# A change to a kernel

A Trainium2 kernel in Tile for eight cores. Each change is traced through the code before it is run; then its result is given, and at the end why.

## The inputs

From the reference program:

~~~python
D_MODEL = 1024
BATCH = 1
SEQ = 256
DEPTH = 1
HEAD_DIM = 64
N_Q_HEADS = D_MODEL // HEAD_DIM
N_KV_HEADS = N_Q_HEADS // 4
Q_PER_KV = N_Q_HEADS // N_KV_HEADS
ATTN_WIDTH = N_Q_HEADS * HEAD_DIM
KV_WIDTH = N_KV_HEADS * HEAD_DIM
WINDOW = 128
ATTN_BLOCK = 128
ROPE_THETA = 10000.0
CONV_WIDTH = D_MODEL
CONV_KERNEL = 3
N_BRANCH = 2
IN_WIDTH = ATTN_WIDTH + 2 * KV_WIDTH + 3 * CONV_WIDTH + N_BRANCH * D_MODEL
N_EXPERTS = 32
TOP_K = 4
D_FF = D_MODEL
SWIGLU_LIMIT = 7.0
SWIGLU_ALPHA = 1.702
MOE_BLOCK = 128
RMS_EPS = 1e-5
kernel_name = "hybrid_swa_shortconv_moe_block"
_drawn_inputs = setup_float32
def setup_float32(seed: int = 0) -> dict:
    key = jax.random.key(0)
    ks = jax.random.split(key, 20)
    f32 = jnp.float32
    nrm = lambda k, shape, s: jax.random.normal(k, shape, f32) * s
    L = DEPTH
    return {
        "x": nrm(ks[0], (BATCH, SEQ, D_MODEL), 1.0),
        "g_mix": 1.0 + nrm(ks[1], (L, D_MODEL), 0.02),
        "w_in": nrm(ks[2], (L, D_MODEL, IN_WIDTH), D_MODEL ** -0.5),
        "b_in": nrm(ks[3], (L, IN_WIDTH), 0.02),
        "sinks": nrm(ks[4], (L, N_Q_HEADS), 0.5),
        "w_conv": nrm(ks[5], (L, CONV_KERNEL, CONV_WIDTH), CONV_KERNEL ** -0.5),
        "w_attn_o": nrm(ks[6], (L, ATTN_WIDTH, D_MODEL), ATTN_WIDTH ** -0.5),
        "w_conv_o": nrm(ks[7], (L, CONV_WIDTH, D_MODEL), CONV_WIDTH ** -0.5),
        "w_out": nrm(ks[8], (L, D_MODEL, D_MODEL), D_MODEL ** -0.5),
        "g_ffn": 1.0 + nrm(ks[9], (L, D_MODEL), 0.02),
        "w_router": nrm(ks[10], (L, D_MODEL, N_EXPERTS), D_MODEL ** -0.5),
        "b_router": nrm(ks[11], (L, N_EXPERTS), 0.01),
        "w_gate": nrm(ks[12], (L, N_EXPERTS, D_MODEL, D_FF), D_MODEL ** -0.5),
        "b_gate": nrm(ks[13], (L, N_EXPERTS, D_FF), 0.02),
        "w_up": nrm(ks[14], (L, N_EXPERTS, D_MODEL, D_FF), D_MODEL ** -0.5),
        "b_up": nrm(ks[15], (L, N_EXPERTS, D_FF), 0.02),
        "w_down": nrm(ks[16], (L, N_EXPERTS, D_FF, D_MODEL), D_FF ** -0.5),
        "b_down": nrm(ks[17], (L, N_EXPERTS, D_MODEL), 0.02),
        "g_final": 1.0 + nrm(ks[18], (D_MODEL,), 0.02),
    }
def setup_float32(seed=0):
    import zlib
    import numpy as np
    out = dict(_drawn_inputs(seed))
    spreads = {}
    factors = {'sinks': 4.911, 'b_gate': 6.776, 'b_up': 8.0, 'b_down': 6.53, 'g_final': 2.902}
    for name, (base, spread) in spreads.items():
        noise = np.random.default_rng([zlib.crc32(name.encode()), seed]).standard_normal(out[name].shape)
        drawn = base * np.exp(spread * noise) if base else spread * noise
        out[name] = __import__('jax').numpy.asarray(drawn.astype(out[name].dtype))
    for name, factor in factors.items():
        out[name] = (out[name] * factor).astype(out[name].dtype)
    return out
def setup_inputs():
    return {k: jnp.asarray(v).astype(jnp.bfloat16) for k, v in setup_float32(0).items()}
~~~

## The kernel

This version passes the check below. Parts that the changes do not touch are left out, as marked.

~~~python
import math
import ml_dtypes
import numpy as np
from concourse import bass, mybir
from concourse.replica_groups import get_hbm_peer
ALL = ("core_a", "core_b", "hbm")
GROUPS = [list(range(8))]
BF = mybir.dt.bfloat16
F32 = mybir.dt.float32
OP = mybir.AluOpType
ACT = mybir.ActivationFunctionType
AX = mybir.AxisListType
CAP = 64
MORE = 256 - CAP
NWARM = 18
NCH = 4
CW = 1024 // NCH
def input_shard_spec():
    return {
        "sinks": (None, ALL),
        "w_conv": (None, None, ALL),
        "w_attn_o": (None, None, ALL),
        "w_conv_o": (None, None, ALL),
        "w_out": (None, None, ALL),
        "w_router": (None, ALL, None),
        "w_gate": (None, ALL, None, None),
        "b_gate": (None, ALL, None),
        "w_up": (None, ALL, None, None),
        "b_up": (None, ALL, None),
        "w_down": (None, ALL, None, None),
        "b_down": (None, ALL, None),
    }
def rope_tables():
    inv = 10000.0 ** (-np.arange(32, dtype=np.float32) / 32)
    ang = np.arange(256, dtype=np.float32)[None, :] * inv[:, None].astype(np.float32)
    return np.concatenate([np.cos(ang), np.sin(ang)], axis=1).astype(ml_dtypes.bfloat16)
def kernel(tc, ins, outs):
    nc = tc.nc
    sync = mybir.DependencyInfo(mybir.DependencyClass.Sync, mybir.DependencyReason.DATA)
    pid_s = nc.sync.partition_id()
    pid_v = nc.vector.partition_id()
    kvh = pid_s // 2
    with (
        tc.sbuf_pool(name="wts", bufs=1) as wp,
        tc.sbuf_pool(name="cst", bufs=1) as cp,
# ... lines 46 to 48 left out
    ):
        n_ps = [0]
        def psum(shape, dt=F32):
            n_ps[0] += 1
            return pp.tile(shape, dt, name=f"ps{n_ps[0]}", tag="ps")
        x = ap.tile([128, 2, 1024], BF, name="x", tag="x4")
        nc.sync.dma_start(out=x[:, 0, :], in_=ins["x"][0, 0:128, :])
        nc.scalar.dma_start(out=x[:, 1, :], in_=ins["x"][0, 128:256, :])
        gT = cp.tile([128, 8], BF, name="gT")
        nc.scalar.dma_start(out=gT[:], in_=ins["g_mix"][0].rearrange("(p o) -> p o", p=128))
        w_in = ins["w_in"][0].rearrange("(p o) f -> p o f", o=8)
        b_in = ins["b_in"]
        def slot(name, shape, dt, tag):
            return wp.tile(shape, dt, name=name, tag=tag)
        mrk = cp.tile([1, 2], F32, name="mrk")
        half_s = (pid_s % 2) * 4
        pair_s = pid_s // 2
        def wseg(off, dst, n=256):
            nc.sync.dma_start(out=dst, in_=w_in[:, bass.ds(half_s, 4), bass.ds(off, n)])
            return dst
        s0 = slot("wqcc", [128, 2, 4, 256], BF, "w_gate30")
        s1 = slot("wcxcb", [128, 2, 4, 256], BF, "w_gate31")
        s2 = slot("wgagc", [128, 2, 4, 256], BF, "w_gate32")
        s3 = slot("wkv", [128, 4, 192], BF, "w_gate33")
        wq = wseg(pair_s * 256, s0[:, 0])
        wk0 = wseg(pair_s * 64 + 1024, s3[:, :, 64:128], 64)
        wv = wseg(pair_s * 64 + 1280, s3[:, :, 128:192], 64)
        tab32 = cp.tile([32, 512], BF, name="tab32")
        nc.scalar.dma_start(out=tab32[:], in_=nc.inline_tensor(rope_tables(), name="rope")[:, :])
        wcc = wseg(pair_s * 256 + 2560, s0[:, 1])
        wcx = wseg(pair_s * 256 + 3584, s1[:, 0])
        wcb = wseg(pair_s * 256 + 1536, s1[:, 1])
        wga = wseg(pair_s * 256 + 4608, s2[:, 0])
        wgc = wseg(pair_s * 256 + 5632, s2[:, 1])
        snk = cp.tile([1, 2], BF, name="snk")
        nc.sync.dma_start(out=snk[:], in_=ins["sinks"][0].unsqueeze(0))
        wc3 = cp.tile([3, 128], BF, name="wc3")
        nc.sync.dma_start(out=wc3[:], in_=ins["w_conv"][0])
        s4 = slot("waoco", [128, 2, 8, 128], BF, "w_up30")
        wao, wco = s4[:, 0], s4[:, 1]
        nc.sync.dma_start(out=wco, in_=ins["w_conv_o"][0].rearrange("(p o) f -> p o f", p=128))
        nc.sync.dma_start(out=wao, in_=ins["w_attn_o"][0].rearrange("(p o) f -> p o f", p=128))
        wou = wp.tile([128, 8, 128], BF, name="wou")
        nc.sync.dma_start(out=wou[:], in_=ins["w_out"][0].rearrange("(p o) f -> p o f", p=128))
        one = cp.tile([128, 128], F32, name="one")
        nc.vector.memset(one[:], 1.0)
        mhalf = cp.tile([128, 2], F32, name="mhalf")
        nc.vector.memset(mhalf[:], -0.5)
        onesb = cp.tile([128, 256], BF, name="onesb")
        nc.vector.memset(onesb[:], 1.0)
        zero = cp.tile([128, 128], F32, name="zero")
        nc.vector.memset(zero[:], 0.0)
        warm = cp.tile([128, 512], BF, name="warm")
        nc.vector.memset(warm[:], 0.0)
        atl = cp.tile([128, 2], F32, name="atl")
        nc.scalar.activation(atl[:], mhalf[:], ACT.Exp)
        ident = cp.tile([128, 128], BF, name="ident")
        nc.gpsimd.affine_select(ident[:], one[:], pattern=[[-1, 128]], compare_op=OP.is_equal, fill=0.0, base=0, channel_multiplier=1)
        mask = cp.tile([128, 2, 128], BF, name="mask")
        nc.gpsimd.affine_select(mask[:, 0, :], zero[:], pattern=[[1, 128]], compare_op=OP.is_ge, fill=-1e9, base=-1, channel_multiplier=-1)
        nc.gpsimd.affine_select(mask[:, 1, :], zero[:], pattern=[[-1, 128]], compare_op=OP.is_ge, fill=-1e9, base=0, channel_multiplier=1)
        ltri = cp.tile([128, 128], BF, name="ltri")
        nc.gpsimd.affine_select(ltri[:], one[:], pattern=[[1, 128]], compare_op=OP.is_ge, fill=0.0, base=-1, channel_multiplier=-1)
        iot = cp.tile([128, CAP], F32, name="iot")
        nc.gpsimd.iota(iot[:], pattern=[[1, CAP]], base=0, channel_multiplier=0, allow_small_or_imprecise_dtypes=True)
        i32c = cp.tile([128, 32], F32, name="i32c")
        last_iota = nc.gpsimd.iota(i32c[:], pattern=[[1, 32]], base=0, channel_multiplier=0, allow_small_or_imprecise_dtypes=True)
        for st in ("e1", "e2", "c", "o"):
            tc.hold_ready_signals(GROUPS, last_iota.ins, stream=st)
        def keep_warm(n, after=()):
            pw_ = psum([128, 512])
            for _ in range(n):
                w_ = nc.tensor.matmul(pw_[:], warm[:, 0:128], warm[:], start=True, stop=True)
                for i in after:
                    tc.add_manual_dep(w_.ins, i.ins.name, sync, reason="keep warm")
        keep_warm(NWARM)
        sel4 = cp.tile([32, 4, 32], BF, name="sel4")
        nc.vector.tensor_copy(sel4[:], ident[0:32, 0:32].unsqueeze(1).to_broadcast([32, 4, 32]))
        pst0 = psum([128, 512])
        nc.tensor.matmul(pst0[:], sel4[:].rearrange("p a b -> p (a b)"), tab32[:], start=True, stop=True)
        tab = cp.tile([128, 512], BF, name="tab")
        nc.scalar.activation(tab[:], pst0[:], ACT.Copy)
        cos, sin = tab[:, 0:256], tab[:, 256:512]
        ss1 = ap.tile([128, 2], F32, name="ss1")
        junk = slot("junk", [128, 1024], BF, "w_gate22")
        junkv = slot("junkv", [128, 1024], BF, "w_gate23")
        nc.scalar.activation(junk[:], x[:, 0, :], ACT.Square, accum_out=ss1[:, 0:1])
        nc.vector.scalar_tensor_tensor(junkv[:], x[:, 1, :], 1.0, x[:, 1, :], OP.mult, OP.mult, accum_out=ss1[:, 1:2])
        ms1 = ap.tile([128, 2], F32, name="ms1")
        rs1 = ap.tile([128, 2], F32, name="rs1")
        half_v = (pid_v % 2) * 4
        gTf = cp.tile([128, 4], F32, name="gTf")
        nc.vector.tensor_copy(gTf[:], gT[:, bass.ds(half_v, 4)])
        hn = slot("hn", [128, 2, 4, 128], BF, "w_gate20")
        hT = slot("hT", [128, 4, 256], BF, "w_up31")
        nc.vector.tensor_scalar(ms1[:], ss1[:], 1.0 / 1024.0, 1e-5, OP.mult, OP.add)
        pw1 = nc.gpsimd.tensor_tensor(rs1[:], ms1[:], mhalf[:], OP.pow)
        pid_g = nc.gpsimd.partition_id()
        kva = pid_g // 2
        brow = cp.tile([7, 128], BF, name="brow")
        bv = cp.tile([1, 64], BF, name="bv")
        with tc.issue_after(pw1.ins):
            nc.gpsimd.dma_start(out=brow[0:1, :], in_=b_in[:, bass.ds(pid_g * 128, 128)])
            nc.gpsimd.dma_start(out=brow[1:2, 0:64], in_=b_in[:, bass.ds(kva * 64 + 1024, 64)])
            nc.gpsimd.dma_start(out=brow[1:2, 64:128], in_=b_in[:, bass.ds(kva * 64 + 1024, 64)])
            nc.gpsimd.dma_start(
                out=brow[2:7, :],
                in_=b_in[:, 1536:].rearrange("a (s f) -> (a s) f", f=1024)[:, bass.ds(pid_g * 128, 128)],
            )
            nc.gpsimd.dma_start(out=bv[:], in_=b_in[:, bass.ds(kva * 64 + 1280, 64)])
        for t in range(2):
            nc.vector.tensor_scalar(
                hn[:, t].rearrange("k o p -> k p o"),
                x[:, t, :].rearrange("k (p o) -> k p o", o=8)[:, :, bass.ds(half_v, 4)],
                rs1[:, t : t + 1],
                None,
                OP.mult,
            )
            ps = psum([128, 4, 128], BF)
            for o in range(4):
                nc.tensor.transpose(ps[:, o, :], hn[:, t, o, :], ident[:])
            tt = slice(t * 128, (t + 1) * 128)
            if t == 0:
                nc.vector.tensor_tensor(hT[:, :, tt], ps[:], gTf[:].unsqueeze(2).to_broadcast([128, 4, 128]), OP.mult)
            else:
                for o in range(4):
                    nc.scalar.activation(hT[:, o, tt], ps[:, o, :], ACT.Copy, scale=gTf[:, o : o + 1])
        stream = []
        small = []
        nosync = mybir.DependencyInfo(mybir.DependencyClass.NoSync, mybir.DependencyReason.DATA)
        def bulk(t, src, after=(), split_last=False):
            n = src.shape[1] // 2
            parts = [slice(0, n), slice(n, 2 * n)]
            if split_last:
                cuts = [0, 2, 4, 5, 6, 8]
                parts = [slice(a, b) for a, b in zip(cuts, cuts[1:])]
            for part in parts:
                d = nc.sync.dma_start(out=t[:, part], in_=src[:, part])
                if part.start % n:
                    continue
                for w in after:
                    tc.add_manual_dep(d.ins, w.ins.name, nosync, reason="slot order")
                if len(stream) >= 4:
                    tc.add_manual_dep(d.ins, stream[-4].ins.name, sync, reason="pace")
                stream.append(d)
                if len(stream) % 2 and len(stream) > 4 and small:
                    dst, src2 = small.pop(0)
                    nc.sync.dma_start(out=dst, in_=src2)
        wg, wu, wd = {}, {}, {}
        def load_gate_up(e, nm, dst, after=()):
            src = ins[nm][0, e].rearrange("(p o) f -> p o f", p=128)
            for h in range(4):
                t = slot(f"{nm}{e}{h}", [128, 2, 1024], BF, f"{nm}{e}{h}")
                bulk(t, src[:, 2 * h : 2 * h + 2, :], after)
                dst[e, h] = t
        def load_down(c):
            for e in range(4):
                t = slot(f"w_down{e}{c}", [128, 8, CW], BF, f"{('w_gate', 'w_up')[c % 2]}{c // 2}{e}")
                src = ins["w_down"][0, e].rearrange("(f p) d -> p f d", p=128)[:, :, c * CW : (c + 1) * CW]
                bulk(t, src, split_last=(c == NCH - 1 and e == 3))
                wd[e, c] = t
        gfw = cp.tile([1, 1024], BF, name="gfw")
        gfo = cp.tile([1, 128], BF, name="gfo")
        wr = cp.tile([128, 32], BF, name="wr")
        brt = cp.tile([16, 32], BF, name="brt")
        bgr = cp.tile([32, 2, 128], BF, name="bgr")
        bdn = cp.tile([4, 1024], BF, name="bdn")
        gfr = cp.tile([1, 1024], BF, name="gfr")
        small += [
            (gfw[:], ins["g_ffn"][:]),
            (gfo[:], ins["g_ffn"][:, bass.ds(pid_s * 128, 128)]),
            (wr[:], ins["w_router"][0]),
            (brt[:], ins["b_router"][0].partition_broadcast(16)),
            (bgr[:, 0, :], ins["b_gate"][0].rearrange("e (f m) -> (e f) m", m=128)),
            (bgr[:, 1, :], ins["b_up"][0].rearrange("e (f m) -> (e f) m", m=128)),
            (bdn[:], ins["b_down"][0]),
            (gfr[:], ins["g_final"][:].unsqueeze(0)),
        ]
        for e in range(2):
            load_gate_up(e, "w_gate", wg)
            load_gate_up(e, "w_up", wu)
        def exchange(name, every, mine, **pat):
            with tc.collective(replica_groups=GROUPS, shared_outs=[every], sems=1, stream=name) as cc:
                (recv,) = cc.sems
                inc = cc.remote_dma_broadcast_einops(every, mine, remote_sem=recv, **pat)
                cc.wait_inc(recv, inc, acquire=[every])
        pid_t = nc.tensor.partition_id()
        own_t = (pid_t % 2) * 128
        peer_t = 128 - own_t
        nc.vector.tensor_copy(s3[:, :, 0:64], wk0)
        selkk = cp.tile([64, 128], BF, name="selkk")
        for j in range(2):
            nc.vector.tensor_copy(selkk[:, 64 * j : 64 * j + 64], ident[0:64, 0:64])
        snd = slot("snd", [128, 7, 256], BF, "w_up33")
        rcv = slot("rcv", [128, 7, 256], BF, "w_up32")
        n_ev = [0]
        def peer_part(k, w, dyn=True):
            ps = psum([128, 256])
            for o in range(4):
                nc.tensor.matmul(ps[:], w[:, o, bass.ds(peer_t, 128)] if dyn else w[:, o, :], hT[:, o, :], start=(o == 0), stop=(o == 3))
            n_ev[0] += 1
            if n_ev[0] % 2:
                nc.scalar.activation(snd[:, k, :], ps[:], ACT.Copy)
            else:
                nc.vector.tensor_copy(snd[:, k, :], ps[:])
        def send(name, ks):
            sl = slice(ks[0], ks[-1] + 1)
            with tc.collective(replica_groups=GROUPS, shared_outs=[rcv[:, sl]], sems=1, stream=name) as cc:
                for arm in tc.SwitchCoreId([mybir.EngineType.Pool], n=128):
                    p = get_hbm_peer(arm.pa)
                    cc.remote_dma(
                        rcv[:, sl], snd[:, sl], remote_sem=cc.sems[0], pid=p.peer_pid, routing_id=p.peer_routing_id, dma_engine_mask=p.peer_dma_mask
                    )
                cc.wait_inc(cc.sems[0], bin(p.peer_dma_mask).count("1"), acquire=[rcv[:, sl]])
        peer_part(0, wq)
        peer_part(1, s3[:, :, 64:192], dyn=False)
        send("e1", [0, 1])
        for k, w in ((2, wcc), (3, wcx), (4, wcb), (5, wga), (6, wgc)):
            peer_part(k, w)
        send("e2", [2, 3, 4, 5, 6])
        mark = nc.gpsimd.memset(mrk[:], 0.0)
        tc.keep_in_program_order(mark)
        for st in ("mg", "lg", "x2", "pk", "rn"):
            tc.hold_ready_signals(GROUPS, mark.ins, stream=st)
        psb0 = psum([128, 8], BF)
        nc.tensor.transpose(psb0[:, 0:7], brow[:], ident[0:7, 0:7])
        bc = cp.tile([128, 7], F32, name="bc")
        nc.vector.tensor_copy(bc[:], psb0[:, 0:7])
        bch = cp.tile([128, 2], F32, name="bch")
        nc.vector.tensor_scalar(bch[:], bc[:, 5:7], 0.5, None, OP.mult)
        def proj(w, k):
            ps = psum([128, 256])
            for o in range(4):
                nc.tensor.matmul(ps[:], w[:, o, bass.ds(own_t, 128)], hT[:, o, :], start=(o == 0), stop=False)
            nc.tensor.matmul(ps[:], ident[:], rcv[:, k, :], start=False, stop=True)
            return ps
        def proj_k():
            ps = psum([128, 256])
            for o in range(4):
                nc.tensor.matmul(ps[:], s3[:, o, 0:128], hT[:, o, :], start=(o == 0), stop=False)
            nc.tensor.matmul(ps[:], selkk[:], rcv[0:64, 1, :], start=False, stop=True)
            return ps
        rot = cp.tile([128, 2, 2, 32], BF, name="rot")
        idv = ident[:].rearrange("p (h j d) -> p h j d", h=2, j=2)
        nc.vector.tensor_scalar(rot[:, :, 0, :], idv[:, :, 1, :], -1.0, None, OP.mult)
        nc.vector.tensor_copy(rot[:, :, 1, :], idv[:, :, 0, :])
        rot = rot[:].rearrange("p h j d -> p (h j d)")
        qk = []
        qkp = slot("qkp", [128, 4, 256], BF, "w_gate21")
        rpp = slot("rpp", [128, 4, 256], F32, "w_gate22")
        for j in range(2):
            ps = proj_k() if j else proj(wq, 0)
            raw, r = qkp[:, 2 * j], qkp[:, 2 * j + 1]
            a, b = rpp[:, 2 * j], rpp[:, 2 * j + 1]
            nc.scalar.activation(raw, ps[:], ACT.Identity, bias=bc[:, j : j + 1])
            pr = psum([128, 256])
            nc.tensor.matmul(pr[:], rot, raw, start=True, stop=True)
            nc.vector.scalar_tensor_tensor(a, ps[:], bc[:, j : j + 1], cos, OP.add, OP.mult)
            nc.vector.tensor_tensor(b, pr[:], sin, OP.mult)
# ... lines 308 to 310 left out
        v = ap.tile([128, 2, 64], BF, name="v")
        psv = psum([128, 2, 64])
        for t in range(2):
            tt = slice(t * 128, (t + 1) * 128)
            for o in range(4):
                nc.tensor.matmul(psv[:, t, :], hT[:, o, tt], s3[:, o, 128:192], start=(o == 0), stop=False)
            nc.tensor.matmul(psv[:, t, :], rcv[64:128, 1, tt], ident[64:128, 64:128], start=False, stop=False)
            nc.tensor.matmul(psv[:, t, :], onesb[0:1, 0:128], bv[:], start=False, stop=True)
        nc.scalar.activation(v[:], psv[:], ACT.Copy)
        pw = psum([128, 4], BF)
        nc.tensor.transpose(pw[:, 0:3], wc3[:], ident[0:3, 0:3])
        wcv = cp.tile([128, 3], F32, name="wcv")
        nc.vector.tensor_copy(wcv[:], pw[:, 0:3])
        sk = cp.tile([128, 2], F32, name="sk")
        psk = psum([128, 2])
        nc.tensor.matmul(psk[:], onesb[0:1, 0:128], snk[:], start=True, stop=True)
        nc.vector.tensor_copy(sk[:], psk[:])
        cvp = slot("cvp", [128, 4, 256], F32, "w_up21")
        cc_sb = cvp[:, 0]
        psc = proj(wcc, 2)
        nc.scalar.activation(cc_sb, psc[:], ACT.Identity, bias=bc[:, 3:4])
        sc = []
        mx = ap.tile([128, 2, 2], F32, name="mx")
        for h in range(2):
            s = psum([128, 3, 128])
            pb = slice(64 * h, 64 * h + 64)
            nc.tensor.matmul(s[:, 0, :], ident[:], mask[:, 1, :], start=True, stop=False)
            nc.tensor.matmul(s[:, 0, :], qT[pb, 0:128], kT[pb, 0:128], start=False, stop=True)
            nc.tensor.matmul(s[:, 1:3, :], ident[:], mask[:], start=True, stop=False)
            nc.tensor.matmul(s[:, 1:3, :], qT[pb, 128:256], kT[pb, :], start=False, stop=True)
            nc.vector.tensor_reduce(mx[:, h, 0:1], s[:, 0, :], axis=AX.X, op=OP.max)
            nc.vector.tensor_reduce(mx[:, h, 1:2], s[:, 1:3, :], axis=AX.XY, op=OP.max)
            sc.append(s)
        m = ap.tile([128, 2, 2], F32, name="m")
        skb = sk[:].unsqueeze(2).to_broadcast([128, 2, 2])
        nc.vector.scalar_tensor_tensor(m[:], mx[:], 0.125, skb, OP.mult, OP.max)
        nm_ = ap.tile([128, 2, 2], F32, name="nm")
        nc.vector.tensor_scalar(nm_[:], m[:], -1.0, None, OP.mult)
        esd = ap.tile([128, 2, 2], F32, name="esd")
        nc.vector.tensor_tensor(esd[:], skb, m[:], OP.subtract)
        den = ap.tile([128, 2, 2], F32, name="den")
        pr_ = slot("probs", [128, 2, 3, 128], BF, "w_gate23")
# ... lines 353 to 355 left out
        es = ap.tile([128, 2, 2], F32, name="es")
        nc.scalar.activation(es[:], esd[:], ACT.Exp)
        dn2 = ap.tile([128, 2, 2], F32, name="dn2")
        nc.vector.tensor_tensor(dn2[:], den[:], es[:], OP.add)
        rd = ap.tile([128, 2, 2], F32, name="rd")
# ... lines 361 to 372 left out
        oc = ap.tile([128, 2, 256], BF, name="oc")
        oc_w = [nc.vector.scalar_tensor_tensor(oc[:, 1, :], psb[:], bc[:, 2:3], y3, OP.add, OP.mult)]
        co_all = ap.tile([128, 2, 8, 256], BF, name="co_all", tag="big8")
# ... lines 376 to 379 left out
        for h in range(2):
# ... lines 381 to 383 left out
            for j in range(3):
                nc.tensor.transpose(pt[:, j, :], pr_[:, h, j, :], ident[:])
            if h == 0:
                nc.vector.tensor_copy(pT[:, h], pt[:])
            else:
                nc.scalar.activation(pT[:, h], pt[:], ACT.Copy)
            ob = slice(64 * h, 64 * h + 64)
            nc.tensor.matmul(po[ob, 0:128], v[:, 0, :], pT[:, h, 0, :], start=True, stop=True)
            nc.tensor.matmul(po[ob, 128:256], v[:, 0, :], pT[:, h, 1, :], start=True, stop=False)
            nc.tensor.matmul(po[ob, 128:256], v[:, 1, :], pT[:, h, 2, :], start=False, stop=True)
        oc_w.append(nc.scalar.activation(oc[:, 0, :], po[:], ACT.Copy))
        exchange("o", o_all, oc[:, 0, :], repeat="R (a o) t -> S (R a) o t", sizes={"o": 8})
        tg = []
        for k, w in ((0, wga), (1, wgc)):
            ps = proj(w, 5 + k)
            t = ap.tile([128, 256], F32, name=f"tg{k}")
            oc_w.append(nc.scalar.activation(t[:], ps[:], ACT.Tanh, scale=0.5, bias=bch[:, k : k + 1]))
            tg.append(t)
        atl3 = cp.tile([128, 1], F32, name="atl3")
        nc.scalar.activation(atl3[:], tg[1][:, 0:1], ACT.Copy)
        nc.scalar.activation(atl3[:], one[:, 0:1], ACT.Sqrt)
        load_gate_up(2, "w_gate", wg, oc_w)
        load_gate_up(2, "w_up", wu)
        load_gate_up(3, "w_gate", wg)
        sel16f = cp.tile([128, 16], F32, name="sel16f")
        nc.vector.tensor_reduce(sel16f[:], ident[:].rearrange("k (r a) -> k a r", a=16), axis=AX.X, op=OP.add)
        sel32 = cp.tile([128, 32], BF, name="sel32")
        nc.vector.memset(sel32[:], 0.0)
        nc.vector.tensor_copy(sel32[:, 0:16], sel16f[:])
        selx = cp.tile([128, 16], BF, name="selx")
        nc.vector.tensor_copy(selx[:], ident[:, bass.ds(pid_v * 16, 16)])
        iown = cp.tile([128, 4], F32, name="iown")
        nc.vector.tensor_copy(iown[:], i32c[:, bass.ds(pid_v * 4, 4)])
        xs = ap.tile([128, 2, 128], BF, name="xs")
        nc.vector.tensor_copy(xs[:], x[:, :, bass.ds(pid_v * 128, 128)])
        psx0 = psum([128, 2, 128], BF)
        for t in range(2):
            nc.tensor.transpose(psx0[:, t, :], xs[:, t, :], ident[:])
        xsT = ap.tile([128, 256], BF, name="xsT")
        nc.vector.tensor_copy(xsT[:], psx0[:].rearrange("p t k -> p (t k)"))
        gfTf = cp.tile([128, 8], F32, name="gfTf")
        psgf = psum([128, 9])
        for o in range(8):
            nc.tensor.matmul(psgf[:, o : o + 1], gfw[0:1, o::8], onesb[0:1, 0:1], start=True, stop=True)
        nc.tensor.matmul(psgf[:, 8:9], gfo[:], onesb[0:1, 0:1], start=True, stop=True)
        nc.vector.tensor_copy(gfTf[:], psgf[:, 0:8])
        gfof = cp.tile([128, 1], F32, name="gfof")
        nc.vector.tensor_copy(gfof[:], psgf[:, 8:9])
        wrg = cp.tile([128, 32], F32, name="wrg")
        nc.vector.tensor_scalar(wrg[:], wr[:], gfof[:, 0:1], None, OP.mult)
        gfin = cp.tile([128, 1024], BF, name="gfin")
        for k in range(2):
            psg0 = psum([128, 512])
            nc.tensor.matmul(psg0[:], onesb[0:1, 0:128], gfr[:, k * 512 : (k + 1) * 512], start=True, stop=True)
            nc.vector.tensor_copy(gfin[:, k * 512 : (k + 1) * 512], psg0[:])
        psbg = psum([128, 2, 32], BF)
        for k in range(2):
            nc.tensor.transpose(psbg[:, k, :], bgr[:, k, :], ident[0:32, 0:32])
        bgu = cp.tile([128, 2, 32], F32, name="bgu")
        nc.vector.tensor_copy(bgu, psbg[:])
        mm = []
        for k, w, src in ((1, wco, c_all), (0, wao, o_all)):
# ... lines 446 to 448 left out
            ma = ap.tile([128, 256], F32, name=f"ma{k}")
            nc.vector.scalar_tensor_tensor(ma[:], tg[k][:], 1.0, ps[:], OP.add, OP.mult)
            mm.append(ma)
        mg = ap.tile([128, 256], BF, name="mg")
        nc.vector.tensor_tensor(mg[:], mm[0][:], mm[1][:], OP.add)
        mg_all = ap.tile([128, 8, 256], BF, name="mg_all", tag="big4")
        exchange("mg", mg_all[:], mg[:], repeat="R (a o) t -> S (R a) o t", sizes={"o": 8})
        psd = psum([128, 256])
        for r in range(8):
            nc.tensor.matmul(psd[:], wou[:, r, :], mg_all[:, r, :], start=(r == 0), stop=(r == 7))
        x2T = ap.tile([128, 256], F32, name="x2T")
        nc.vector.scalar_tensor_tensor(x2T[:], psd[:], 0.5, xsT[:], OP.mult, OP.add)
        sq = ap.tile([128, 256], F32, name="sq")
        nc.scalar.activation(sq[:], x2T[:], ACT.Square)
        psl = psum([128, 2, 33])
        for t in range(2):
            ts = slice(t * 128, (t + 1) * 128)
            nc.tensor.matmul(psl[:, t, 0:32], x2T[:, ts], wrg[:], start=True, stop=True)
            nc.tensor.matmul(psl[:, t, 32:33], sq[:, ts], one[:, 0:1], start=True, stop=True)
        lgp = ap.tile([128, 2, 33], F32, name="lgp")
        nc.vector.tensor_copy(lgp[:], psl[:])
        lgg = ap.tile([128, 2, 33], F32, name="lgg")
        exchange("lg", lgg[:], lgp[:], rearrange="R (S a) t f -> S (R a) t f")
        x2b = ap.tile([128, 256], BF, name="x2b")
        nc.vector.tensor_copy(x2b[:], x2T[:])
        ps2 = psum([128, 2, 128], BF)
        for t in range(2):
            nc.tensor.transpose(ps2[:, t, :], x2b[:, t * 128 : (t + 1) * 128], ident[:])
        x2n = ap.tile([128, 2, 128], BF, name="x2n")
        nc.scalar.activation(x2n[:], ps2[:], ACT.Copy)
        x2a = ap.tile([128, 2, 1024], BF, name="x2a")
        exchange("x2", x2a[:].rearrange("p t (r f) -> p t r f", r=8), x2n[:], repeat="R p t f -> S p t R f")
        lgr = psum([16, 2, 33])
        nc.tensor.matmul(lgr[:], sel16f[:], lgg[:], start=True, stop=True)
        ms2 = ap.tile([16, 2], F32, name="ms2")
        raw_i = nc.vector.tensor_scalar(ms2[:], lgr[:, :, 32], 1.0 / 1024.0, 1e-5, OP.mult, OP.add)
        keep_warm(8, after=[raw_i])
        pk = ap.tile([16, 2, 9], F32, name="pk")
        sd2 = ap.tile([16, 2], F32, name="sd2")
# ... lines 488 to 490 left out
        lg = ap.tile([16, 2, 32], F32, name="lg")
        mx8 = ap.tile([16, 2, 8], F32, name="mx8")
        ix8 = ap.tile([16, 2, 8], mybir.dt.uint32, name="ix8")
# ... lines 494 to 499 left out
        pka = ap.tile([128, 2, 9], F32, name="pka")
        exchange("pk", pka[:], pk[:], repeat="R a t f -> S (R a) t f")
        ix8f = pka[:, :, 4:8]
        hit = ap.tile([128, 2, 4, 4], F32, name="hit")
        nc.vector.tensor_tensor(
            hit[:], iown[:].unsqueeze(1).unsqueeze(3).to_broadcast([128, 2, 4, 4]), ix8f.unsqueeze(2).to_broadcast([128, 2, 4, 4]), OP.is_equal
        )
        selo = ap.tile([128, 2, 4], F32, name="selo")
        nc.vector.tensor_reduce(selo[:], hit[:], axis=AX.X, op=OP.add)
        selb = ap.tile([128, 2, 4], BF, name="selb")
        nc.vector.tensor_copy(selb[:], selo[:])
        psn = psum([1, 4])
        for t in range(2):
            nc.tensor.matmul(psn[:], onesb[:, 0:1], selb[:, t, :], start=(t == 0), stop=(t == 1))
        nmax = ap.tile([1, 1], F32, name="nmax")
        nc.vector.tensor_reduce(nmax[:], psn[:], axis=AX.X, op=OP.max)
        nint = ap.tile([1, 1], mybir.dt.int32, name="nint")
        nc.vector.tensor_copy(nint[:], nmax[:])
        count = nc.values_load(nint[0:1, 0:1], min_val=0, max_val=256)
        ed = ap.tile([128, 2, 4], F32, name="ed")
        raw_i = nc.vector.tensor_tensor(ed[:], pka[:, :, 0:4], pka[:, :, 0:1].to_broadcast([128, 2, 4]), OP.subtract)
        ew = ap.tile([128, 2, 4], F32, name="ew")
# ... lines 522 to 527 left out
        off = ap.tile([128, 2, 4], F32, name="off")
        nc.vector.tensor_scalar(off[:], selo[:], -1024.0, 1024.0, OP.mult, OP.add)
        pos = ap.tile([128, 2, 4], F32, name="pos")
        nc.vector.tensor_tensor(pos[:], pps[:], off[:], OP.add)
        oh = ap.tile([128, 2, 4, CAP], BF, name="oh")
        pg = ap.tile([128, 2, 4, CAP], BF, name="pg")
# ... lines 534 to 538 left out
        hg = ap.tile([128, 8, 4 * CAP], BF, name="hg", tag="big4")
# ... lines 540 to 551 left out
        sw = ap.tile([128, 2], F32, name="sw")
        nc.vector.tensor_reduce(sw[:], ew[:], axis=AX.X, op=OP.add)
        rsw = ap.tile([128, 2], F32, name="rsw")
        nc.vector.reciprocal(rsw[:], sw[:])
        tw = ap.tile([128, 2, 4], F32, name="tw")
        nc.vector.tensor_tensor(tw[:], ew[:], rsw[:].unsqueeze(2).to_broadcast([128, 2, 4]), OP.mult)
        hw = ap.tile([128, 2, 4, 4], F32, name="hw")
        nc.vector.tensor_tensor(hw[:], hit[:], tw[:].unsqueeze(2).to_broadcast([128, 2, 4, 4]), OP.mult)
        ownw = ap.tile([128, 2, 4], F32, name="ownw")
        nc.vector.tensor_reduce(ownw[:], hw[:], axis=AX.X, op=OP.add)
        ownb = ap.tile([128, 2, 4], BF, name="ownb")
        nc.vector.tensor_copy(ownb[:], ownw[:])
        ownh = ap.tile([128, 2, 4], F32, name="ownh")
        nc.vector.tensor_scalar(ownh[:], ownw[:], 0.5, None, OP.mult)
        pwt = ap.tile([128, 2, 4, CAP], BF, name="pwt")
        for t in range(2):
            nc.vector.tensor_tensor(pwt[:, t], oh[:, t], ownh[:, t, :].unsqueeze(2).to_broadcast([128, 4, CAP]), OP.mult)
        pc = ap.tile([128, 2, 256], BF, name="pc")
# ... lines 570 to 577 left out
        wT = ap.tile([4, 256], BF, name="wT")
        nc.scalar.activation(wT[:], psw[:].rearrange("p t k -> p (t k)"), ACT.Copy)
        load_gate_up(3, "w_up", wu, py_w)
        yx = ap.tile([128, 2, 1024], BF, name="yx")
        nc.gpsimd.memset(yx[:], 0.0)
        wdx = ap.tile([128, 8, CW], BF, name="wdx", tag="x4")
        fbt = ap.tile([128, 4096], BF, name="fbt", tag="big8")
# ... lines 585 to 587 left out
        hgx = ap.tile([128, 8, MORE], BF, name="hgx")
        tmx = ap.tile([128, 4, MORE], F32, name="tmx")
        pcx = ap.tile([128, 2, 256], BF, name="pcx")
        ybx = ap.tile([128, 2, CW], BF, name="ybx")
        posx = ap.tile([128, 2], F32, name="posx")
# ... lines 593 to 652 left out
        ewp = ap.tile([128, 4, 8, CAP], F32, name="ewp", tag="big8")
        for e in range(4):
# ... lines 655 to 678 left out
            a = ap.tile([128, 8, CAP], BF, name=f"aT{e}")
# ... lines 680 to 684 left out
        atl2 = cp.tile([128, 1], F32, name="atl2")
        nc.scalar.activation(atl2[:], aT[3][:, 0, 0:1], ACT.Copy)
        nc.scalar.activation(atl2[:], one[:, 0:1], ACT.Sqrt)
        ssf = ap.tile([64, 3], F32, name="ssf")
        ss3 = ap.tile([64, 1], F32, name="ss3")
        msl = ap.tile([64, 1], F32, name="msl")
        rsl = ap.tile([64, 1], F32, name="rsl")
        rs3 = ap.tile([128, 2], F32, name="rs3")
        HEAD = (NCH - 1) * CW
# ... lines 694 to 698 left out
        atr = ap.tile([128, 3, 128], BF, name="atr")
        adT = ap.tile([128, 3, 256], BF, name="adT")
        dsel = cp.tile([128, 128], BF, name="dsel")
# ... lines 702 to 704 left out
        def open_acc(c):
            cs = slice(c * CW, (c + 1) * CW)
            acc[c] = [psum([128, CW]) for _ in range(2)]
            for t in range(2):
                nc.tensor.matmul(acc[c][t][:], wT[:, t * 128 : (t + 1) * 128], bdn[:, cs], start=True, stop=False)
                nc.tensor.matmul(acc[c][t][:], ident[:], yx[:, t, cs], start=False, stop=False)
                nc.tensor.matmul(acc[c][t][:], dsel[:], x2a[:, t, cs], start=False, stop=False)
        def down(ps, c, g, fk, end=7):
            for f, k in fk:
                nc.tensor.matmul(ps[64 * k : 64 * k + 64, :], aT[2 * g + k][:, f, :], wd[2 * g + k, c][:, f, :], start=(f == 0), stop=(f == (end if k else 7)))
        def evac(ps):
            yb = tp.tile([128, CW], BF, name="yb", bufs=3)
            nc.scalar.activation(yb[:], ps[:], ACT.Copy)
            return yb
        def combine(c, g, yb):
            for t in range(2):
                nc.tensor.matmul(acc[c][t][:], pc[:, g, t * 128 : (t + 1) * 128], yb[:], start=False, stop=(g == 1))
        def close_acc(c, dst):
            nc.vector.tensor_copy(dst[:, 0, :], acc[c][0][:])
            nc.scalar.activation(dst[:, 1, :], acc[c][1][:], ACT.Copy)
        both = [(f, k) for f in range(8) for k in range(2)]
        with tc.manual_schedule(engines={mybir.EngineType.PE}):
# ... lines 727 to 751 left out
            tc.add_manual_dep(late.ins, stream[-3].ins.name, sync, reason="behind the weights")
# ... lines 753 to 766 left out
            def own(src):
                ps = psum([64, src.shape[-1]])
                for t in range(2):
                    nc.tensor.matmul(ps[32 * t : 32 * t + 32, :], sel32[:], src[:, t, :], start=True, stop=True)
                return ps
# ... lines 772 to 777 left out
        def spread(name, dst, src):
            with tc.collective(replica_groups=GROUPS, shared_outs=[dst], sems=1, stream=name) as cc:
                (recv,) = cc.sems
                inc = 0
                for t in range(2):
                    inc += cc.remote_dma_broadcast_einops(dst[:, t, :], src[32 * t : 32 * t + 16, :], remote_sem=recv, repeat="R a f -> S (R a) f")
                cc.wait_inc(recv, inc, acquire=[dst])
        junk2 = tp.tile([64, 512], BF, name="junk2", bufs=1)
        with tc.manual_schedule(engines={mybir.EngineType.DVE}):
# ... lines 787 to 798 left out
            def scale(eng, t, cs):
                xo = xg[:, t, cs]
                if eng is nc.scalar:
                    nc.scalar.activation(xo, xo, ACT.Copy, scale=rs3[:, t : t + 1])
                else:
                    nc.vector.tensor_scalar(xo, xo, rs3[:, t : t + 1], None, OP.mult)
            A, B = slice(0, 640), slice(640, 1024)
# ... lines 806 to 813 left out
~~~

## The check

Each version is built for the chip and then run in the instruction-level simulator with its race detector on. The run must end, and the outputs must be finite and agree with the reference within bounds. A version can fail by a data race, a semaphore race, a deadlock, NaN or inf, wrong values, a read of memory that it has not written, or a refusal by the build. The simulator fills memory that was never written with NaN and refuses most reads of bytes that still belong to an earlier tile. Tile gives a tile its slot at its first write; tiles of one tag take their slots in the order in which the code first writes them, while other ready work may be reordered; a deadlock over slots is found when the kernel is built.

## Change 1, to the kernel above

~~~diff
--- before.py
+++ after.py
@@ -4,6 +4,7 @@
 from concourse import bass, mybir
 from concourse.replica_groups import get_hbm_peer
 ALL = ("core_a", "core_b", "hbm")
+SWAP = ("hbm", "core_a", "core_b")
 GROUPS = [list(range(8))]
 BF = mybir.dt.bfloat16
 F32 = mybir.dt.float32
@@ -21,8 +22,8 @@
         "w_conv": (None, None, ALL),
         "w_attn_o": (None, None, ALL),
         "w_conv_o": (None, None, ALL),
-        "w_out": (None, None, ALL),
-        "w_router": (None, ALL, None),
+        "w_out": (None, None, SWAP),
+        "w_router": (None, SWAP, None),
         "w_gate": (None, ALL, None, None),
         "b_gate": (None, ALL, None),
         "w_up": (None, ALL, None, None),
@@ -51,18 +52,22 @@
         def psum(shape, dt=F32):
             n_ps[0] += 1
             return pp.tile(shape, dt, name=f"ps{n_ps[0]}", tag="ps")
-        x = ap.tile([128, 2, 1024], BF, name="x", tag="x4")
-        nc.sync.dma_start(out=x[:, 0, :], in_=ins["x"][0, 0:128, :])
-        nc.scalar.dma_start(out=x[:, 1, :], in_=ins["x"][0, 128:256, :])
-        gT = cp.tile([128, 8], BF, name="gT")
-        nc.scalar.dma_start(out=gT[:], in_=ins["g_mix"][0].rearrange("(p o) -> p o", p=128))
-        w_in = ins["w_in"][0].rearrange("(p o) f -> p o f", o=8)
-        b_in = ins["b_in"]
+        half_s = (pid_s % 2) * 4
+        pair_s = pid_s // 2
         def slot(name, shape, dt, tag):
             return wp.tile(shape, dt, name=name, tag=tag)
+        s4 = slot("waoco", [128, 2, 8, 128], BF, "w_up30")
+        wao, wco = s4[:, 0], s4[:, 1]
+        nc.sync.dma_start(out=wco, in_=ins["w_conv_o"][0].rearrange("(p o) f -> p o f", p=128))
+        nc.sync.dma_start(out=wao, in_=ins["w_attn_o"][0].rearrange("(p o) f -> p o f", p=128))
+        gr = cp.tile([1, 1024], BF, name="gr")
+        nc.scalar.dma_start(out=gr[:], in_=ins["g_mix"][:])
+        x = ap.tile([128, 2, 512], BF, name="x", tag="x4")
+        for t in range(2):
+            nc.sync.dma_start(out=x[:, t, :], in_=ins["x"][0, t * 128 : (t + 1) * 128, bass.ds((pid_s % 2) * 512, 512)])
+        w_in = ins["w_in"][0].rearrange("(o p) f -> p o f", p=128)
+        b_in = ins["b_in"]
         mrk = cp.tile([1, 2], F32, name="mrk")
-        half_s = (pid_s % 2) * 4
-        pair_s = pid_s // 2
         def wseg(off, dst, n=256):
             nc.sync.dma_start(out=dst, in_=w_in[:, bass.ds(half_s, 4), bass.ds(off, n)])
             return dst
@@ -84,10 +89,6 @@
         nc.sync.dma_start(out=snk[:], in_=ins["sinks"][0].unsqueeze(0))
         wc3 = cp.tile([3, 128], BF, name="wc3")
         nc.sync.dma_start(out=wc3[:], in_=ins["w_conv"][0])
-        s4 = slot("waoco", [128, 2, 8, 128], BF, "w_up30")
-        wao, wco = s4[:, 0], s4[:, 1]
-        nc.sync.dma_start(out=wco, in_=ins["w_conv_o"][0].rearrange("(p o) f -> p o f", p=128))
-        nc.sync.dma_start(out=wao, in_=ins["w_attn_o"][0].rearrange("(p o) f -> p o f", p=128))
         wou = wp.tile([128, 8, 128], BF, name="wou")
         nc.sync.dma_start(out=wou[:], in_=ins["w_out"][0].rearrange("(p o) f -> p o f", p=128))
         one = cp.tile([128, 128], F32, name="one")
@@ -129,25 +130,27 @@
         tab = cp.tile([128, 512], BF, name="tab")
         nc.scalar.activation(tab[:], pst0[:], ACT.Copy)
         cos, sin = tab[:, 0:256], tab[:, 256:512]
+        snd = slot("snd", [128, 4 + 7 * 256], BF, "w_up33")
+        rcv = slot("rcv", [128, 4 + 7 * 256], BF, "w_up32")
+        snd7, rcv7 = (b[:, 4:].rearrange("p (k t) -> p k t", k=7) for b in (snd, rcv))
         ss1 = ap.tile([128, 2], F32, name="ss1")
-        junk = slot("junk", [128, 1024], BF, "w_gate22")
-        junkv = slot("junkv", [128, 1024], BF, "w_gate23")
+        junk = slot("junk", [128, 512], BF, "w_gate22")
+        junkv = slot("junkv", [128, 512], BF, "w_gate23")
         nc.scalar.activation(junk[:], x[:, 0, :], ACT.Square, accum_out=ss1[:, 0:1])
         nc.vector.scalar_tensor_tensor(junkv[:], x[:, 1, :], 1.0, x[:, 1, :], OP.mult, OP.mult, accum_out=ss1[:, 1:2])
-        ms1 = ap.tile([128, 2], F32, name="ms1")
-        rs1 = ap.tile([128, 2], F32, name="rs1")
+        nc.vector.tensor_copy(snd[:, 0:4].bitcast(F32), ss1[:])
         half_v = (pid_v % 2) * 4
+        psgt = psum([128, 8])
+        for o in range(8):
+            nc.tensor.matmul(psgt[:, o : o + 1], gr[0:1, o * 128 : (o + 1) * 128], onesb[0:1, 0:1], start=True, stop=True)
         gTf = cp.tile([128, 4], F32, name="gTf")
-        nc.vector.tensor_copy(gTf[:], gT[:, bass.ds(half_v, 4)])
-        hn = slot("hn", [128, 2, 4, 128], BF, "w_gate20")
+        nc.vector.tensor_copy(gTf[:], psgt[:, bass.ds(half_v, 4)])
         hT = slot("hT", [128, 4, 256], BF, "w_up31")
-        nc.vector.tensor_scalar(ms1[:], ss1[:], 1.0 / 1024.0, 1e-5, OP.mult, OP.add)
-        pw1 = nc.gpsimd.tensor_tensor(rs1[:], ms1[:], mhalf[:], OP.pow)
         pid_g = nc.gpsimd.partition_id()
         kva = pid_g // 2
         brow = cp.tile([7, 128], BF, name="brow")
         bv = cp.tile([1, 64], BF, name="bv")
-        with tc.issue_after(pw1.ins):
+        with tc.issue_after(last_iota.ins):
             nc.gpsimd.dma_start(out=brow[0:1, :], in_=b_in[:, bass.ds(pid_g * 128, 128)])
             nc.gpsimd.dma_start(out=brow[1:2, 0:64], in_=b_in[:, bass.ds(kva * 64 + 1024, 64)])
             nc.gpsimd.dma_start(out=brow[1:2, 64:128], in_=b_in[:, bass.ds(kva * 64 + 1024, 64)])
@@ -157,16 +160,9 @@
             )
             nc.gpsimd.dma_start(out=bv[:], in_=b_in[:, bass.ds(kva * 64 + 1280, 64)])
         for t in range(2):
-            nc.vector.tensor_scalar(
-                hn[:, t].rearrange("k o p -> k p o"),
-                x[:, t, :].rearrange("k (p o) -> k p o", o=8)[:, :, bass.ds(half_v, 4)],
-                rs1[:, t : t + 1],
-                None,
-                OP.mult,
-            )
             ps = psum([128, 4, 128], BF)
             for o in range(4):
-                nc.tensor.transpose(ps[:, o, :], hn[:, t, o, :], ident[:])
+                nc.tensor.transpose(ps[:, o, :], x[:, t, o * 128 : (o + 1) * 128], ident[:])
             tt = slice(t * 128, (t + 1) * 128)
             if t == 0:
                 nc.vector.tensor_tensor(hT[:, :, tt], ps[:], gTf[:].unsqueeze(2).to_broadcast([128, 4, 128]), OP.mult)
@@ -216,7 +212,7 @@
         gfr = cp.tile([1, 1024], BF, name="gfr")
         small += [
             (gfw[:], ins["g_ffn"][:]),
-            (gfo[:], ins["g_ffn"][:, bass.ds(pid_s * 128, 128)]),
+            (gfo[:], ins["g_ffn"][:, bass.ds((pid_s % 2) * 512 + pair_s * 128, 128)]),
             (wr[:], ins["w_router"][0]),
             (brt[:], ins["b_router"][0].partition_broadcast(16)),
             (bgr[:, 0, :], ins["b_gate"][0].rearrange("e (f m) -> (e f) m", m=128)),
@@ -239,8 +235,6 @@
         selkk = cp.tile([64, 128], BF, name="selkk")
         for j in range(2):
             nc.vector.tensor_copy(selkk[:, 64 * j : 64 * j + 64], ident[0:64, 0:64])
-        snd = slot("snd", [128, 7, 256], BF, "w_up33")
-        rcv = slot("rcv", [128, 7, 256], BF, "w_up32")
         n_ev = [0]
         def peer_part(k, w, dyn=True):
             ps = psum([128, 256])
@@ -248,11 +242,11 @@
                 nc.tensor.matmul(ps[:], w[:, o, bass.ds(peer_t, 128)] if dyn else w[:, o, :], hT[:, o, :], start=(o == 0), stop=(o == 3))
             n_ev[0] += 1
             if n_ev[0] % 2:
-                nc.scalar.activation(snd[:, k, :], ps[:], ACT.Copy)
+                nc.scalar.activation(snd7[:, k, :], ps[:], ACT.Copy)
             else:
-                nc.vector.tensor_copy(snd[:, k, :], ps[:])
+                nc.vector.tensor_copy(snd7[:, k, :], ps[:])
         def send(name, ks):
-            sl = slice(ks[0], ks[-1] + 1)
+            sl = slice(4 + 256 * ks[0] if ks[0] else 0, 4 + 256 * (ks[-1] + 1))
             with tc.collective(replica_groups=GROUPS, shared_outs=[rcv[:, sl]], sems=1, stream=name) as cc:
                 for arm in tc.SwitchCoreId([mybir.EngineType.Pool], n=128):
                     p = get_hbm_peer(arm.pa)
@@ -266,6 +260,21 @@
         for k, w in ((2, wcc), (3, wcx), (4, wcb), (5, wga), (6, wgc)):
             peer_part(k, w)
         send("e2", [2, 3, 4, 5, 6])
+        ms1 = ap.tile([128, 2], F32, name="ms1")
+        rs1 = ap.tile([128, 2], F32, name="rs1")
+        nc.vector.tensor_tensor(ms1[:], ss1[:], rcv[:, 0:4].bitcast(F32), OP.add)
+        nc.vector.tensor_scalar(ms1[:], ms1[:], 1.0 / 1024.0, 1e-5, OP.mult, OP.add)
+        nc.gpsimd.tensor_tensor(rs1[:], ms1[:], mhalf[:], OP.pow)
+        dg = slot("dg", [128, 2, 128], F32, "w_gate22")
+        psr = psum([128, 2, 128])
+        for t in range(2):
+            nc.vector.tensor_scalar(dg[:, t, :], ident[:], rs1[:, t : t + 1], None, OP.mult)
+            nc.tensor.matmul(psr[:, t, :], one[:], dg[:, t, :], start=True, stop=True)
+        rsb = psr[:].rearrange("p t k -> p (t k)")
+        hS = slot("hS", [128, 4, 256], BF, "w_gate20")
+        nc.vector.tensor_tensor(hS[:], hT[:], rsb.unsqueeze(1).to_broadcast([128, 4, 256]), OP.mult)
+        for sl in (slice(0, 2), slice(2, 7)):
+            nc.vector.tensor_tensor(rcv7[:, sl], rcv7[:, sl], rsb.unsqueeze(1).to_broadcast([128, sl.stop - sl.start, 256]), OP.mult)
         mark = nc.gpsimd.memset(mrk[:], 0.0)
         tc.keep_in_program_order(mark)
         for st in ("mg", "lg", "x2", "pk", "rn"):
@@ -279,14 +288,14 @@
         def proj(w, k):
             ps = psum([128, 256])
             for o in range(4):
-                nc.tensor.matmul(ps[:], w[:, o, bass.ds(own_t, 128)], hT[:, o, :], start=(o == 0), stop=False)
-            nc.tensor.matmul(ps[:], ident[:], rcv[:, k, :], start=False, stop=True)
+                nc.tensor.matmul(ps[:], w[:, o, bass.ds(own_t, 128)], hS[:, o, :], start=(o == 0), stop=False)
+            nc.tensor.matmul(ps[:], ident[:], rcv7[:, k, :], start=False, stop=True)
             return ps
         def proj_k():
             ps = psum([128, 256])
             for o in range(4):
-                nc.tensor.matmul(ps[:], s3[:, o, 0:128], hT[:, o, :], start=(o == 0), stop=False)
-            nc.tensor.matmul(ps[:], selkk[:], rcv[0:64, 1, :], start=False, stop=True)
+                nc.tensor.matmul(ps[:], s3[:, o, 0:128], hS[:, o, :], start=(o == 0), stop=False)
+            nc.tensor.matmul(ps[:], selkk[:], rcv7[0:64, 1, :], start=False, stop=True)
             return ps
         rot = cp.tile([128, 2, 2, 32], BF, name="rot")
         idv = ident[:].rearrange("p (h j d) -> p h j d", h=2, j=2)
@@ -313,8 +322,8 @@
         for t in range(2):
             tt = slice(t * 128, (t + 1) * 128)
             for o in range(4):
-                nc.tensor.matmul(psv[:, t, :], hT[:, o, tt], s3[:, o, 128:192], start=(o == 0), stop=False)
-            nc.tensor.matmul(psv[:, t, :], rcv[64:128, 1, tt], ident[64:128, 64:128], start=False, stop=False)
+                nc.tensor.matmul(psv[:, t, :], hS[:, o, tt], s3[:, o, 128:192], start=(o == 0), stop=False)
+            nc.tensor.matmul(psv[:, t, :], rcv7[64:128, 1, tt], ident[64:128, 64:128], start=False, stop=False)
             nc.tensor.matmul(psv[:, t, :], onesb[0:1, 0:128], bv[:], start=False, stop=True)
         nc.scalar.activation(v[:], psv[:], ACT.Copy)
         pw = psum([128, 4], BF)
@@ -415,7 +424,7 @@
         iown = cp.tile([128, 4], F32, name="iown")
         nc.vector.tensor_copy(iown[:], i32c[:, bass.ds(pid_v * 4, 4)])
         xs = ap.tile([128, 2, 128], BF, name="xs")
-        nc.vector.tensor_copy(xs[:], x[:, :, bass.ds(pid_v * 128, 128)])
+        nc.vector.tensor_copy(xs[:], x[:, :, bass.ds((pid_v // 2) * 128, 128)])
         psx0 = psum([128, 2, 128], BF)
         for t in range(2):
             nc.tensor.transpose(psx0[:, t, :], xs[:, t, :], ident[:])
@@ -476,8 +485,12 @@
             nc.tensor.transpose(ps2[:, t, :], x2b[:, t * 128 : (t + 1) * 128], ident[:])
         x2n = ap.tile([128, 2, 128], BF, name="x2n")
         nc.scalar.activation(x2n[:], ps2[:], ACT.Copy)
+        x2r = slot("x2r", [128, 2, 8, 128], BF, "w_up31")
+        exchange("x2", x2r[:], x2n[:], repeat="R p t f -> S p t R f")
         x2a = ap.tile([128, 2, 1024], BF, name="x2a")
-        exchange("x2", x2a[:].rearrange("p t (r f) -> p t r f", r=8), x2n[:], repeat="R p t f -> S p t R f")
+        for h in range(2):
+            cp_ = nc.scalar.copy if h else nc.gpsimd.tensor_copy
+            cp_(x2a[:].rearrange("p t (h b f) -> p t h b f", h=2, b=4)[:, :, h], x2r[:].rearrange("p t (b h) f -> p t h b f", h=2)[:, :, h])
         lgr = psum([16, 2, 33])
         nc.tensor.matmul(lgr[:], sel16f[:], lgg[:], start=True, stop=True)
         ms2 = ap.tile([16, 2], F32, name="ms2")
~~~

### Trace

1. The hunks in order:
 - `SWAP` is added; `w_out` columns and `w_router` rows are sharded by it.
 - `s4` (tag `w_up30`) loads first. `gr` [1,1024] replaces `gT`. `x` shrinks to [128,2,512] (tag `x4`). `w_in` becomes `"(o p) f -> p o f"`.
 - `snd`/`rcv` become [128,1796] and are allocated earlier, with views `snd7`/`rcv7`. `junk`/`junkv` are halved, `ss1` is copied into `snd[:, 0:4]`, and `psgt` gives `gTf`. `hn` goes, and `issue_after` moves to `last_iota`.
 - Transposes read `x`; `gfo` and `xs` take new offsets.
 - `send` takes new slices. After e2 come `ms1`, `rs1`, `dg` (`w_gate22`), `psr`, `hS` (`w_gate20`) and an in-place scale of `rcv7`.
 - `proj`, `proj_k` and `psv` read `hS`/`rcv7`.
 - The x2 exchange lands in `x2r` (`w_up31`) and is then copied into `x2a`.

2. Does the contraction still pair the right features? `w_in[:, ds(half_s,4)]` with `(o p)` holds rows (half·4+o)·128+p. `x` holds columns half·512 onward, so the transpose of `x[:, t, o*128:(o+1)*128]` puts feature half·512+o·128+p on partition p. At o=0, 2, 3 with half=1 these are 512+p, 768+p, 896+p on both sides. `psgt[:, o]` is `gr[o*128+p]`, and `ds(half_v,4)` picks the same four. They match.

3. `psgt` receives eight single matmuls with start=True in one bank. The Trainium skill's PSUM page says `first_mm` clears bits over the bank and leaves data alone; none of these accumulate, so every column survives. The reader is one fp32 DVE copy out of PSUM, legal at a 4-byte offset.

4. Normalisation is now late. `hT` is x·g without the rms factor, so the peer's partial arrives unscaled. `hS = hT * rsb` scales the own half and `rcv7 * rsb` the received half, both before `proj` adds them. Biases `bc` and `bv` are added after or separately, so they stay unscaled. All five projections, K and V read scaled operands: `ident @ rcv7[:, k]`, `selkk @ rcv7[0:64,1]`, `rcv7[64:128,1,tt]`. The loop over `slice(0,2)` and `slice(2,7)` covers k=0..6, each once.

5. Is `rs1` the whole row's? `ss1[:,t]` sums 512 squares; the peer holds the other 512 for the same tokens. `snd[:, 0:4].bitcast(F32)` is 16 bytes/2 = 8 bytes, two floats at offset 0, aligned. `send("e1", [0,1])` gives slice 0:516 (4+256·2) and carries them; e2 gives 516:1796 (4+256·2 to 4+256·7). The ranges abut without overlap, and 1796 is the tile width. The sum uses `ss1 + rcv[:, 0:4]`, then 1/1024 and eps. Correct.

6. `psr[:, t, :] = one.T @ dg[:, t]`, with `dg[k,n] = ident[k,n]*rs1[k,t]`: every partition gets rs of token n. Both operands are fp32. The view `p (t k)` matches the token order of `hT`'s 256 columns. Each DVE multiply has one SBUF and one PSUM tensor input, so the rule that a second PSUM input reads as zeros is not touched. Outputs go to SBUF in bf16.

7. Can the in-place multiply of `rcv7` race with incoming data? `cc.wait_inc(..., acquire=[rcv[:, sl]])` precedes each read of its slice. The first multiply touches 4:516 only, while e2 may still be landing at 516:1796; these are disjoint bytes. The second follows e2's acquire. Later matmul reads are tracked as read-after-write. No pair is unordered.

8. Deadlock around `psr`? It stays live until the k=2..6 multiply, which waits for e2. Later PSUM tiles may stall behind it, but e2's sends depend only on `peer_part`, which uses `hT` and earlier banks. The pow on Pool waits for e1, whose send needs `snd` 0:516, filled before it. Nothing upstream of e1 or e2 reads `rs1`. The wait ends.

9. Slot order. `w_gate22`: junk, dg, rpp, weights; `dg` is written before `rpp` in code, and its readers are the two matmuls. `w_gate20`: hS, then weights of expert 2, which follow `oc_w`; the last readers of `hS` are the `proj(wgc,6)` matmuls, ahead of the Tanh in `oc_w`. `w_up33`/`w_up32`: snd, rcv, then expert 3. `w_up31`: hT, x2r, then `load_gate_up(3,"w_up")`, which is written after the copies. `x2r` is 2·8·128·2 = 4096 bytes, equal to the slot; `snd` is 3592.

10. `x2r` is a shared output in a slot that held `hT`. Could a peer write it while `hT` is read? The readers of `hT` end at `hS`, now that `proj` and `psv` use `hS`. The ready signal of stream x2 is held to `mark`, and the slot must be released by `hS` as well. Does that loop? `hS` needs pow, which precedes `mark` on Pool and needs only e1. Moreover, a peer's x2 data depends on the mg exchange of all eight cores, and a core's mg needs its own `hS`, so every `hT` read lies causally earlier. That closes the suspicion.

11. The shards. Peer is pid%2, so ALL gives pid = 4a+2b+h. SWAP gives index 4h+2a+b = 4(pid%2)+pid//2. Core 5 holds block 4+2=6, columns 768:896. `xs` there reads 512+2·128=768 through local offset 256. `gfo` reads `(pid_s%2)*512+pair_s*128` = 768. `w_router` rows are the same block. The logit sums over cores ignore order.

12. `x2r` is ordered by R = 2b+h. The view `(b h)` at h goes to `x2a` view `(h b f)`, block 4h+b. R=5 gives b=2, h=1, block 6: agrees with step 11. Both halves are written, so all of `x2a` is defined before `wT`/`dsel` use. The h=0 copy is on GpSimd from SBUF to SBUF, legal; h=1 is on ScalarE. The Pool copy waits on x2 arrivals whose sends precede it, so pk is not caught.

13. `mg_all` and `wou`: `mg` still comes from ALL-sharded `w_attn_o`/`w_conv_o`, and `wou` rows are whole; only its columns move. Consistent with `xsT`.

14. Removed waits: pw1 ordered the bias DMAs; they now sit behind `last_iota` and write fresh `brow`/`bv`. `onesb` is memset before `psgt`. Growth is `gr`, about 2 KiB, less `gT`; the pool total cannot be formed from the printed lines. Lines 361-372 and 376-379 are left out and may call `proj`; the verdict does not rest on them.

15. No fault stands. The riskiest new access is the remote write into `x2r` over `hT`, closed by the `mg` dependency on `hS` and the ready signal held at `mark`. Space and the reuse of a shared slot leave some doubt. The forecast is a pass.

Verdict before the run: it passes the check (chance of passing: 80 in 100).

### Result

The version produced NaN or inf.

~~~text
concourse.bass_interp.WorkerFailure: Worker process crashed during simulation: 2 (exit code 1), 4 (exit code 1)
Worker 2 raised bass_rust.NonfiniteError: snd_202 has 2 nan elements, 0.0030281007751937986%
(The other workers' errors are in this exception's `raised`, and on stderr.)
~~~

## Trying a fix

Worker 2 reports two NaN elements in `snd`; worker 4 also crashed, its text not printed. Two in 0.0030281% is 66048 elements, 128*516: the e1 slice `snd[:, 0:516]`, counted as bf16. Columns 0 to 3 hold two float32 sums per partition, put there by the change's `snd[:, 0:4].bitcast(F32)`. The sums are likely finite, but each one's low half has arbitrary bits, and 254 of 65536 patterns are bf16 NaNs: about one expected among 256 sums. The DMA's source therefore fails the finiteness check. Every bf16 sent must be a number. A rounded sum plus its bf16 remainder fills the same four columns, keeps one message and about 16 bits of precision. The `rcv[:, 0:4].bitcast(F32)` read must change alike.

~~~diff
--- before.py
+++ after.py
@@ -139,5 +139,6 @@
         nc.scalar.activation(junk[:], x[:, 0, :], ACT.Square, accum_out=ss1[:, 0:1])
         nc.vector.scalar_tensor_tensor(junkv[:], x[:, 1, :], 1.0, x[:, 1, :], OP.mult, OP.mult, accum_out=ss1[:, 1:2])
-        nc.vector.tensor_copy(snd[:, 0:4].bitcast(F32), ss1[:])
+        nc.vector.tensor_copy(snd[:, 0:2], ss1[:])
+        nc.vector.tensor_tensor(snd[:, 2:4], ss1[:], snd[:, 0:2], OP.subtract)
         half_v = (pid_v % 2) * 4
         psgt = psum([128, 8])
@@ -263,5 +264,6 @@
         ms1 = ap.tile([128, 2], F32, name="ms1")
         rs1 = ap.tile([128, 2], F32, name="rs1")
-        nc.vector.tensor_tensor(ms1[:], ss1[:], rcv[:, 0:4].bitcast(F32), OP.add)
+        nc.vector.tensor_tensor(ms1[:], ss1[:], rcv[:, 0:2], OP.add)
+        nc.vector.tensor_tensor(ms1[:], ms1[:], rcv[:, 2:4], OP.add)
         nc.vector.tensor_scalar(ms1[:], ms1[:], 1.0 / 1024.0, 1e-5, OP.mult, OP.add)
         nc.gpsimd.tensor_tensor(rs1[:], ms1[:], mhalf[:], OP.pow)
~~~

Both halves of each sum are now ordinary bf16 numbers, so the sent and received slices hold no NaN pattern. Adding them back loses about one part in 100000, far below the bf16 rounding of `hS`. No space is added and the e1 slice keeps its 516 columns. What remains is a fault hidden by the early stop: the remote write to `x2r` over `hT`, or rounding that moves a router choice. A pass is likely. Chance of passing: 82 in 100.

The patched version passed the check.

The run confirms that finite bf16 values in those four columns satisfy the check, and that no second fault stops the version there; it was not run on a chip. The data sent now hold no NaN pattern, which removes the condition that the check reported. The old bytes would have reached the receiver unharmed by a plain copy, so the patch only quiets the check and mends no fault that a chip would meet. The peer's sum gives up its exact float32 value, so the two cores of a pair may scale by slightly different factors.

## Why change 1 failed

The message's element count bears out the rule: the sent operand is scanned under its own dtype, here bf16. Before the change `snd` took bf16 results of `peer_part` alone, and `ss1` stayed in a float32 tile on its own core.

On a chip only the checker objects: the DMA has equal dtypes on both sides, a plain copy by default in the Trainium skill's DMA page, and the receiver reads the bytes back through `rcv[:, 0:4].bitcast(F32)`. Not run.

The trace in hindsight. Step 5 went wrong. It quoted `snd[:, 0:4].bitcast(F32)`, found it "two floats at offset 0, aligned", checked slice bounds and arithmetic, and closed with "Correct". It assumed that bytes written as fp32 and read as fp32 are seen as fp32 in between. The printed `send` moves `snd[:, sl]` with no bitcast, so the transfer's operand is bf16, and the check as printed requires that no NaN or inf turn up. Cores of one parity load the same half of `x`, so the eight cores hold only 2 × 256 = 512 distinct low halves. Odds near 1 in 256 give about two hits among them, and a chance of failure of roughly 86 in 100.

The same step's "16 bytes/2 = 8 bytes" is also muddled: four bf16 elements are 8 bytes.

Step 15 named the write into `x2r` over `hT` as riskiest; the patched version leaves that write as it was and passes. The step left out the exchange that carries raw bits under another dtype. Step 4 has a harmless miscount: beside K and V there are six projections, not five (`wq`, `wcc`, `wcx`, `wcb`, `wga`, `wgc`), and the scaling loop does cover them all. The trace named no fault.

To carry over. When a change packs fp32 values by `bitcast` into a bf16 buffer that is then sent as bf16, read each 16-bit half as bf16 and ask whether a checker that scans for NaN or inf will see one.
